# A change to a kernel

A Trainium2 kernel in Tile. Each change is traced through the code before it is run; then its result is given, and at the end why.

## The inputs

From the reference program:

~~~python
D_MODEL = 1024
BATCH = 1
SEQ = 512
DEPTH = 2
CTX_LEN = 256
GRID_W = 64
ROPE_THETA = 10000.0
NORM_EPS = 1e-6
QBLOCK = 128
HEAD_DIM = 64
GROUP_W = D_MODEL // 4
MIX_W = 4 * GROUP_W
A_HEADS = GROUP_W // HEAD_DIM
A_KV_HEADS = A_HEADS // 2
SSM_HEAD_DIM = 64
SSM_HEADS = GROUP_W // SSM_HEAD_DIM
SSM_STATE = 128
SSM_GROUPS = 2
SSM_CONV = 3
SSM_CHUNK = 64
SSM_CONV_CH = GROUP_W + 2 * SSM_GROUPS * SSM_STATE
C_HEADS = GROUP_W // HEAD_DIM
C_KV_HEADS = C_HEADS // 2
WINDOW = 128
MLA_HEADS = 4
MLA_V_DIM = GROUP_W // MLA_HEADS
MLA_NOPE = 64
MLA_ROPE = 32
MLA_Q_RANK = 192
MLA_KV_RANK = 128
D_FF = 2816
FFN_CONV = 3
A_COLS = (A_HEADS + 2 * A_KV_HEADS) * HEAD_DIM
B_COLS = GROUP_W + SSM_CONV_CH + 2 * SSM_HEADS
C_COLS = (C_HEADS + 2 * C_KV_HEADS) * HEAD_DIM
D_COLS = MLA_Q_RANK + MLA_KV_RANK + MLA_ROPE
IN_COLS = A_COLS + B_COLS + C_COLS + D_COLS
IN_SPLITS = [A_COLS, A_COLS + B_COLS, A_COLS + B_COLS + C_COLS]
~~~

The reference program's inputs, by name, type and shape:

~~~text
x: float32 [1, 512, 1024]
c: float32 [1, 1024]
ctx: float32 [1, 256, 1024]
c_ctx: float32 [1024]
norm1_w: float32 [2, 1024]
w_mod: float32 [2, 1024, 6144]
b_mod: float32 [2, 6144]
w_in: float32 [2, 1024, 2408]
attn_q_norm: float32 [2, 64]
attn_k_norm: float32 [2, 64]
ssm_conv_w: float32 [2, 768, 3]
ssm_conv_b: float32 [2, 768]
ssm_dt_bias: float32 [2, 2, 4]
ssm_a_log: float32 [2, 2, 4]
ssm_d: float32 [2, 4]
ssm_norm_w: float32 [2, 256]
win_sink: float32 [2, 4]
mla_q_norm: float32 [2, 192]
mla_w_uq: float32 [2, 192, 384]
mla_kv_norm: float32 [2, 128]
mla_w_ukv: float32 [2, 128, 512]
w_out: float32 [2, 1024, 1024]
norm2_w: float32 [2, 1024]
ffn_w_up: float32 [2, 1024, 5632]
ffn_conv_w: float32 [2, 2816, 3]
ffn_conv_b: float32 [2, 2816]
ffn_w_down: float32 [2, 2816, 1024]
final_norm_w: float32 [1024]
~~~

## The kernel

This version passes the check below. Parts that the changes do not touch are left out, as marked.

~~~python
from contextlib import ExitStack
import numpy as np
import concourse.bass as bass
import concourse.tile as tile
from concourse import mybir
from concourse._compat import with_exitstack
F32 = mybir.dt.float32
F32R = mybir.dt.float32r
BF16 = mybir.dt.bfloat16
I32 = mybir.dt.int32
AF = mybir.ActivationFunctionType
ALU = mybir.AluOpType
AX = mybir.AxisListType
D = 1024
SEQ = 512
CTX = 256
TOK = SEQ + CTX
DEPTH = 2
KD = D // 128
D_FF = 2816
NJ = D_FF // 128
HD = 64
GRID_W = 64
THETA = 10000.0
EPS = 1e-6
NEG = -1e30
QS = HD ** -0.5
DS = 96 ** -0.5
GROUPS = (2, 4, 6, 8, 10, 12, 14, 16, 19)
LOOK = 3
AHEAD = 10
NA, NC, NS = 0, 0, 12
WY = 4
WA, WC, WM, WD = 0.3, 0.3, 1.0, 1.0
N_S3 = 41
N_W4 = 16
N_TINY = 27
SD = (1, 3)
STEP = 256
NP1 = 8
WP = 0.3
WQ, DQ = 0, 0
V0, V1, HC = 3, 0, 12
TK = 2
POOLK = (1, 3, 5, 7)
UPS = [(j, i) for j in range(NJ) for i in (1, 0)]
LASTM = 4
HA, HB = 0, 2
H2 = [(slice(0, 256), 0), (slice(256, SEQ), 0)]
LAT = slice(0, SEQ)
CT = slice(SEQ, TOK)
SEG = [LAT, CT]
SEGW = [SEQ, CTX]
LC = [(LAT, 0), (CT, 1)]
PARTS = [
    ("n1", 8), ("n2", 8), ("bmod", 48), ("qn", 1), ("kn", 1), ("scw", 18), ("scb", 6), ("snw", 2),
    ("sd", 2), ("mqn", 2), ("mkn", 1), ("fcw", 66), ("fcb", 22), ("sink", 4), ("dtb", 8), ("alog", 8),
]
POFF = {}
_o = 0
for _n, _w in PARTS:
    POFF[_n] = (_o, _w)
    _o += _w
NPAR = _o
CONSTS = [("ident", 128), ("ones", 128), ("sel", 2), ("fnw", 8), ("cosA", 512), ("sinA", 512), ("cosM", 512),
          ("sinM", 512), ("uf", 128), ("ub", 128), ("bones", 128)]
N_CON0 = 266
COFF = {}
_o = 0
for _n, _w in CONSTS:
    COFF[_n] = (_o, _w)
    _o += _w
NCON = _o
SWAP16 = [(i + 16) % 32 for i in range(32)]
SWAP8 = [(i // 16) * 16 + (i + 8) % 16 for i in range(32)]
T_AQ, T_AK, T_CQ, T_CK, T_Z, T_X, T_B, T_C, T_DQ, T_DX, T_DKV = 0, 2, 3, 5, 6, 8, 10, 12, 14, 15, 16
NT_IN = 17
@with_exitstack
def trunk(ctx: ExitStack, tc: tile.TileContext, a, out):
    nc = tc.nc
    pe, act, dve, pool = nc.tensor, nc.scalar, nc.vector, nc.gpsimd
    P1 = ctx.enter_context(tc.tile_pool(name="keep", bufs=1))
    PW = ctx.enter_context(tc.tile_pool(name="work", bufs=2))
    PX = ctx.enter_context(tc.tile_pool(name="spill", bufs=1, space=bass.MemoryType.DRAM))
    xd = PX.tile([128, KD, TOK], F32, name="xd")
    PS = ctx.enter_context(tc.tile_pool(name="ps", bufs=2, space=bass.MemoryType.PSUM))
    def b2(name):
        return PS.tile([128, 1024], F32, tag="b2", name=name, bufs=2)
    def b1(name):
        return PS.tile([128, 512], F32, tag="b1", name=name, bufs=4)
    def acc(name, segs):
        return [b1(name)[:, 0:SEGW[s]] for s in segs]
    def acc2(name, segs):
        t = b2(name)
        return [t[:, SEG[s]] for s in segs]
    def s3(name, dt=F32, shape=(TOK,)):
        n = int(np.prod(shape))
        t = PW.tile([128, TOK], dt, tag="s3", name=name, bufs=N_S3)[:, :n]
        if len(shape) == 2:
            t = t.rearrange("p (a b) -> p a b", b=shape[1])
        elif len(shape) == 3:
            t = t.rearrange("p (a b c) -> p a b c", b=shape[1], c=shape[2])
        return t
    def w4(name, shape=(1024,), dt=F32R):
        n = int(np.prod(shape))
        t = PW.tile([128, 1024], dt, tag="w4", name=name, bufs=N_W4)[:, :n]
        if len(shape) == 2:
            t = t.rearrange("p (a b) -> p a b", b=shape[1])
        elif len(shape) == 3:
            t = t.rearrange("p (a b c) -> p a b c", b=shape[1], c=shape[2])
        return t
    def tiny(name, w=48):
        return PW.tile([128, 48], F32, tag="tiny", name=name, bufs=N_TINY)[:, :w]
    def mm(out, lhsT, rhs, start, stop, **kw):
        pe.matmul(out, lhsT, rhs, start=start, stop=stop, **kw)
    def split(hi, lo, src):
        act.copy(hi, src)
        dve.tensor_tensor(lo, src, hi.bitcast(F32), op=ALU.subtract)
    def psplit(hi, lo, src):
        act.copy(hi, src)
        pool.tensor_tensor(lo, src, hi.bitcast(F32), op=ALU.subtract)
    def run(*streams):
        live = [[g, w, 0.0] for g, w in streams]
        while live:
            s = min(live, key=lambda e: e[2])
            try:
                next(s[0])
                s[2] += 1.0 / s[1]
            except StopIteration:
                live.remove(s)
    def waits(n):
        for _ in range(n):
            yield
    def chain(*gens):
        for g in gens:
            yield from g
    x = []
    def get_x(src, sl=slice(0, TOK), new=True):
        if new:
            x[:] = [s3(f"x{m}") for m in range(KD)]
        for m in range(KD):
            nc.sync.dma_start(x[m][:, sl], src[:, m, sl])
    cT = P1.tile([128, KD, 2], F32, tag="cT", name="cT")
    con = P1.tile([128, NCON], F32, tag="con", name="con")
    par = [P1.tile([128, NPAR], F32, tag=f"par{l}", name=f"par{l}") for l in range(DEPTH)]
    cb = P1.tile([128, 3, 128], BF16, tag="cb", name="cb")
    nc.sync.dma_start(cT, a["cT"])
    nc.sync.dma_start(par[0], a["par"][0])
    nc.sync.dma_start(con[:, :N_CON0], a["con"][:, :N_CON0])
    def C(n):
        o, w = COFF[n]
        return con[:, o:o + w]
    def par_at(l, n, i=0, w=1):
        o, _ = POFF[n]
        return par[l][:, o + i:o + i + w]
    ident, ones, bones = C("ident"), C("ones"), C("bones")
    cact = P1.tile([128, KD, 32], F32, tag="cact", name="cact")
    dve.memset(cact, 0.0)
    act.activation(cact[:, :, 0:2], cT, AF.Silu)
    mod = [P1.tile([128, 2, 48], F32, tag=f"mod{l}", name=f"mod{l}") for l in range(DEPTH)]
    def mod_chunks(l, chs):
        for ch in chs:
            ps = b1("psm")
            for c in range(2):
                for q in range(2):
                    wm = w4("wm", (4, 256), F32)
                    nc.sync.dma_start(wm, a["wmod"][l, 2 * ch + c, q])
                    for g in range(4):
                        mm(ps[32 * g:32 * g + 32, 256 * c:256 * c + 256], cact[:, 4 * q + g, :], wm[:, g, :], q == 0, q == 1,
                           tile_position=(0, 32 * g))
                yield
            row = s3("mrow", F32, (512,))
            act.copy(row, ps)
            for i in range(4):
                mm(ps[:, 2 * i:2 * i + 2], row[:, 128 * i:128 * i + 128], C("sel"), True, True)
            dve.tensor_tensor(
                mod[l][:, :, 4 * ch:4 * ch + 4], ps[:, 0:8].rearrange("p (i t) -> p t i", t=2),
                par_at(l, "bmod", 4 * ch, 4).unsqueeze(1).to_broadcast([128, 2, 4]), op=ALU.add)
            yield
    def mod_pool(l, chs):
        for hc in [2 * ch + c for ch in chs for c in range(2)]:
            accs = s3("macc", F32, (2, 256))
            for q in range(2):
                wm = w4("wm", (4, 256), F32)
                nc.sync.dma_start(wm, a["wmod"][l, hc, q])
                for g in range(4):
                    first = q == 0 and g == 0
                    tmp = accs if first else s3("mtmp", F32, (2, 256))
                    for t in range(2):
                        pool.tensor_scalar(tmp[:, t], wm[:, g], cact[:, 4 * q + g, t:t + 1], 1.0, op0=ALU.mult, op1=ALU.mult)
                    if not first:
                        pool.tensor_tensor(accs, accs, tmp, op=ALU.add)
                    yield
            ps = b1("psm")
            for t in range(2):
                for i in range(2):
                    mm(ps[:, 2 * t + i:2 * t + i + 1], accs[:, t, 128 * i:128 * i + 128], ones[:, 0:1], True, True)
            dve.tensor_tensor(
                mod[l][:, :, 2 * hc:2 * hc + 2], ps[:, 0:4].rearrange("p (t i) -> p t i", i=2),
                par_at(l, "bmod", 2 * hc, 2).unsqueeze(1).to_broadcast([128, 2, 2]), op=ALU.add)
            yield
    def load_w(src, n=KD * 128):
        raw = w4("raw", (1024,), F32)[:, :n]
        nc.sync.dma_start(raw, src)
        hl = (w4("whi")[:, :n], w4("wlo")[:, :n])
        split(*hl, raw)
        return hl
    def rstd_steps(ps, n, w, y):
        v, t = tiny("nv", w), tiny("nt", w)
        dve.tensor_scalar(v, ps[:, :w], 1.0 / n, EPS, op0=ALU.mult, op1=ALU.add)
        yield
        dve.tensor_scalar(t.bitcast(I32), v.bitcast(I32), 1, None, op0=ALU.logical_shift_right)
        yield
        dve.tensor_scalar(y.bitcast(I32), t.bitcast(I32), -1.0, float(0x5F3759DF), op0=ALU.mult, op1=ALU.add)
        yield
        for _ in range(3):
            dve.scalar_tensor_tensor(t, y, -0.5, v, op0=ALU.mult, op1=ALU.mult)
            yield
            dve.tensor_tensor(t, t, y, op=ALU.mult)
            yield
            dve.scalar_tensor_tensor(y, t, 1.5, y, op0=ALU.add, op1=ALU.mult)
            yield
    def rstd_cols(ps, n, w):
        y = tiny("ny", w)
        for _ in rstd_steps(ps, n, w, y):
            pass
        return y
    def bcast(cols, segs, tiles, heads=1):
        for s, ps in zip(segs, tiles):
            for i in range(SEGW[s] // 128):
                for e in range(heads):
                    j = (SEG[s].start // 128 + i) * heads + e
                    n = 128 // heads
                    src, dst = cols[:, j:j + 1].to_broadcast([128, n]), ps[n * e:n * e + n, 128 * i:128 * i + 128]
                    if heads == 1:
                        pe.transpose(dst, src, ident)
                    else:
                        mm(dst, src, ident, True, True, tile_position=(0, n * e))
        return tiles
    def tok_sums(ps, sqs, segs, rhs, w=1):
        for s in segs:
            for j in range(SEG[s].start // 128, SEG[s].stop // 128):
                for i, (sq, r) in enumerate(sqs):
                    mm(ps[:, w * j:w * j + w], sq[:r, 128 * j:128 * j + 128], rhs[:r, :], i == 0, i == len(sqs) - 1)
    class Norm:
        def __init__(self, parts, mods=None, srcs=()):
            self.parts, self.mods, self.srcs, self.ps, self.hls = parts, mods, srcs, None, None
            self.sq, self.hi, self.lo, self.t, self.gens = {}, [], [], {}, []
        def prefetch(self):
            self.hls = [load_w(src) for src in self.srcs]
        def start(self, i, wait=0):
            self.gens.append(self.stats(i, wait))
        def tick(self, n=1):
            for _ in range(n):
                if self.gens and next(self.gens[0], self) is self:
                    self.gens.pop(0)
        def drain(self):
            while self.gens:
                self.tick()
        def square(self, m, sl, eng):
            n = m if m in (0, 7) else 9
            if n == 9:
                sq = s3("sq")
            else:
                if n not in self.sq:
                    self.sq[n] = s3(f"sq{n}")
                sq = self.sq[n]
            act.activation(sq[:, sl], x[m][:, sl], AF.Square)
            if n == 9:
                eng.tensor_tensor(self.sq[0][:, sl], self.sq[0][:, sl], sq[:, sl], op=ALU.add)
# ... lines 271 to 287 left out
        def scales(self, half):
            l, wname, isc, _ = self.mods
            if half == 0:
                self.sct = tiny("msc", 16).rearrange("p (s k) -> p s k", k=8)
            b = 4 * half
            dve.scalar_tensor_tensor(self.sct[:, :, b:b + 4], mod[l][:, :, isc * 8 + b:isc * 8 + b + 4], 1.0,
                                     par_at(l, wname, b, 4).unsqueeze(1).to_broadcast([128, 2, 4]),
                                     op0=ALU.add, op1=ALU.mult)
        def first(self, i, k):
            sl, s = self.parts[i]
            if i == 0 and k % 4 == 0:
                self.scales(k // 4)
            t = s3("ht")[:, :sl.stop - sl.start]
            dve.scalar_tensor_tensor(t, x[k][:, sl], self.sct[:, s, k:k + 1], self.ps[:, sl], op0=ALU.mult, op1=ALU.mult)
            self.t[i, k] = t
# ... lines 303 to 322 left out
    def first_item(norm, tiles, halfway=None):
        def load():
            if norm.hls is None:
                norm.prefetch()
            return norm.hls
# ... lines 328 to 373 left out
    def gemm(items):
        posts = []
        def step():
            for g in list(posts):
                if next(g, posts) is posts:
                    posts.remove(g)
        w = items[0][0]()
        for i, (_, begin, *late) in enumerate(items):
            late = late[0] if late else 0
            quanta, post = begin(w)
            for q, _ in enumerate(quanta):
                if q == late and i + 1 < len(items):
                    w = items[i + 1][0]()
                step()
# ... lines 388 to 407 left out
    def mixers(l, norm, halfway, mods):
        h = (norm.hi, norm.lo)
        wc = l < DEPTH - 1
        both = [0, 1]
        qsegs = both if wc else [0]
        QW = TOK if wc else SEQ
        def in_tile(t, segs, post, mw=128):
            def begin(hl):
                take, rest = post()
                return dense(take, hl, h, segs, mw, STEP), rest
            return (lambda: load_w(a["win"][l, t]), begin)
        def rope(dst, src, cos, sin, mask, rows=slice(0, 128)):
            sh = s3("rsh")
            dve.stream_shuffle(sh[rows, LAT], src[rows, LAT], mask)
            dve.tensor_tensor(dst[rows, LAT], src[rows, LAT], cos[rows], op=ALU.mult)
            pool.tensor_tensor(sh[rows, LAT], sh[rows, LAT], sin[rows], op=ALU.mult)
            dve.tensor_tensor(dst[rows, LAT], dst[rows, LAT], sh[rows, LAT], op=ALU.add)
        class Half:
            def __init__(self, prep, score, todo, vhl, yf, hh, tok0, sink, ctxq):
                self.__dict__.update(locals())
# ... lines 428 to 480 left out
        def values(hf):
            yp = b1("psy")
            vhl = hf.vhl()
            def pr(i, kt, c0, c1):
                if hf.ctxq:
                    return hf.pb[:, i, kt, c0:c1]
                return hf.pa[i][:, kt, c0:c1] if kt < 4 else hf.pb[:, i, kt - 4, c0:c1]
# ... lines 488 to 494 left out
            t = PW.tile([64, 256], F32, tag="yt", name="yt", bufs=1)
            act.copy(t, yp[64:128, 0:256])
            dve.tensor_tensor(hf.yf()[64 * hf.hh:64 * hf.hh + 64, hf.tok0:hf.tok0 + 256], yp[0:64, 0:256], t, op=ALU.add)
        def attention(halves):
            units = []
            for hf in halves:
                units += [(hf, 0)] if hf.ctxq else [(hf, 0), (hf, 1)]
            got = {}
            n = len(units)
            for i in range(n + LOOK + 1):
                for j in range(i, min(n, i + AHEAD + 1)):
                    units[j][0].prep()
                if i < n:
                    got[i] = scores(*units[i])
                j = i - LOOK - 1
                if j >= 0 and (j + 1 == n or units[j + 1][1] == 0):
                    values(units[j][0])
                j = i - LOOK
                if 0 <= j < n:
                    turn(*units[j], got.pop(j))
                yield
        ALL6 = [(j, j, 0, 256) for j in range(6)]
        CTX2 = [(0, 4, 0, 256), (1, 5, 0, 256)]
        def once(f):
            box = []
            def g():
                if not box:
                    box.append(f())
                return box[0]
            return g
        def gqa(q, k, vt, sinkp, banded, ys):
# ... lines 526 to 529 left out
            for kv in range(2):
                r0 = slice(64 * kv, 64 * kv + 64)
                def get_kv(r0=r0, kv=kv):
                    kh, kl = s3("kh", F32R), s3("kl", F32R)
                    for s0, n, d0 in kmap:
                        for r in (slice(0, 64), slice(64, 128)):
                            act.copy(kh[r, d0:d0 + n], k[r0, s0:s0 + n])
                        for r in (slice(0, 64), slice(64, 128)):
                            pool.tensor_tensor(kl[r, d0:d0 + n], k[r0, s0:s0 + n], kh[r0, d0:d0 + n].bitcast(F32),
                                              op=ALU.subtract)
                    vhl = s3("vhl", F32R, (6, 128))
                    psplit(vhl[:, :, 0:64], vhl[:, :, 64:128], vt[:, :, 64 * kv:64 * kv + 64])
                    ys.append(s3("yf"))
                    return kh, kl, vhl, ys[-1]
                get_kv = once(get_kv)
                for hh in range(2):
# ... lines 546 to 548 left out
                    def get_q(kv=kv, rh=rh, rl=rl):
                        qh = s3("qh", F32R)
                        act.copy(qh[rh, :QW], q[kv][rh, :QW])
                        pool.tensor_tensor(qh[rl, :QW], q[kv][rh, :QW], qh[rh, :QW].bitcast(F32), op=ALU.subtract)
                        return qh
                    get_q = once(get_q)
                    def prep(get_kv=get_kv, get_q=get_q):
                        get_kv()
                        get_q()
                    def sink(hd=hd):
                        return None if sinkp is None else (sinkp[0][:, hd:hd + 1], sinkp[1][:, hd:hd + 1])
                    def sc_mm(ps, q0, c0, w, masks=(), get_kv=get_kv, get_q=get_q, rh=rh):
                        kh, kl = get_kv()[:2]
                        qh = get_q()
                        qs = slice(q0, q0 + 128)
                        for o in range(0, w, 512):
                            n = min(512, w - o)
                            mm(ps[:, o:o + n], qh[:, qs], kh[:, c0 + o:c0 + o + n], True, False)
                            ms = [m for m in masks if o <= m[1] < o + n]
                            mm(ps[:, o:o + n], qh[rh, qs], kl[rh, c0 + o:c0 + o + n], False, not ms)
                            for i, (mi, mo) in enumerate(ms):
                                mm(ps[:, mo:mo + 128], cb[:, 0, :], cb[:, mi, :], False, i == len(ms) - 1)
                    def vhl(get_kv=get_kv):
                        return get_kv()[2]
                    def yf(get_kv=get_kv):
                        return get_kv()[3]
                    for hb in range(2):
# ... lines 576 to 597 left out
                        halves.append(Half(prep, score, todo, vhl, yf, hh, 256 * hb, sink, False))
                    if wc:
                        def score(ps, qi, sc_mm=sc_mm):
                            sc_mm(ps, 512 + 128 * qi, cpos, CTX)
                        halves.append(Half(prep, score, CTX2, vhl, yf, hh, SEQ, sink, True))
            return attention(halves)
        qn = tiny("qn", 1)
        dve.tensor_scalar(qn, par_at(l, "qn"), QS, None, op0=ALU.mult)
        def a_post(dst, w, segs):
            def post():
                sq, qw = s3("sq"), s3("qw")
                def take(s, p):
                    act.activation(sq[:, SEG[s]], p, AF.Square)
                    act.activation(qw[:, SEG[s]], p, AF.Copy, scale=w)
                return take, rest(sq, qw)
            def rest(sq, qw):
                pn = b1("psn")
                tok_sums(pn, [(sq, 128)], segs, bones[:, 0:128:64], 2)
                y = rstd_cols(pn, HD, 12 if len(segs) > 1 else 8)
                rope(dst, qw, C("cosA"), C("sinA"), SWAP16)
                yield
                yield
                rs = bcast(y, segs, acc2("psr", segs), 2)
                dve.tensor_tensor(dst[:, LAT], dst[:, LAT], rs[0], op=ALU.mult)
                if len(segs) > 1:
                    dve.tensor_tensor(dst[:, CT], qw[:, CT], rs[1], op=ALU.mult)
                yield
# ... lines 625 to 633 left out
            def load():
                if j == 0:
                    vta.append(s3("vta", F32, (6, 128)))
                    vtc.append(s3("vtc", F32, (6, 128)))
                    box[:] = [(k0, k1, load_w(a["wv"][l][:, 264 * k0:264 * k1], (k1 - k0) * 264))
                              for k0, k1 in ((0, 3), (3, 6), (6, 8))]
# ... lines 640 to 642 left out
                def quanta():
                    for k0, k1, hl in box:
                        for k in range(k0, k1):
                            wsl = slice((k - k0) * 264, (k - k0) * 264 + 264)
                            for jj, (hh, wi) in enumerate(((h[0], 0), (h[1], 0), (h[0], 1))):
                                mm(pv[:, 0:264], hh[k][:, sl], hl[wi][:, wsl], k == 0 and jj == 0,
                                   k == KD - 1 and jj == 2)
                        yield
                def post():
                    act.copy(vta[0][:, j, :], pv[:, 0:128])
                    act.copy(vtc[0][:, j, :], pv[:, 128:256])
                    dve.tensor_copy(dtr[:, j, :], pv[:, 256:264])
                    yield
# ... lines 656 to 658 left out
        def c_post(sc, segs, box):
            def post():
                dst = s3("cqk")
                box.append(dst)
                qw = s3("qw", F32, (SEQ,))
                def take(s, p):
                    act.activation(dst[:, CT] if s else qw, p, AF.Copy, scale=sc)
                return take, rest(dst, qw)
            def rest(dst, qw):
                rope(dst, qw, C("cosA"), C("sinA"), SWAP16)
                yield
            return post
# ... lines 671 to 673 left out
        def d_post(box, segs, r, then=None):
            def post():
                box.append(s3("dlow"))
                t = box[-1]
                def take(s, p):
                    act.copy(t[0:r, SEG[s]], p[0:r])
                return take, then() if then else iter(())
            return post
        def norm_split(srcs, n, segs, res):
            W = TOK if len(segs) > 1 else SEQ
# ... lines 684 to 703 left out
        def q_then():
            mqn = tiny("mqn", 2)
            dve.tensor_scalar(mqn, par_at(l, "mqn", 0, 2), DS, None, op0=ALU.mult)
            kr.append(s3("kr"))
            rr = slice(64, 96)
            rope(kr[0], dq[1], C("cosM"), C("sinM"), SWAP8, rr)
            act.copy(kr[0][rr, CT], dq[1][rr, CT])
            yield from norm_split([(dq[0], 128, mqn[:, 0:1]), (dq[1], 64, mqn[0:64, 1:2])], 192, qsegs, d_low)
        ckv = []
        def kv_then():
            yield from norm_split([(dkv[0], 128, par_at(l, "mkn"))], 128, both, ckv)
# ... lines 715 to 719 left out
        def x_post(i, segs):
            W = TOK if len(segs) > 1 else SEQ
            def post():
                c = s3("cv")
                def take(s, p):
                    b, e, w = SEG[s].start, SEG[s].stop, SEGW[s]
                    act.activation(c[:, b:e], p, AF.Identity, bias=hw[:, 18 + i:19 + i], scale=hw[:, 3 * i + 1:3 * i + 2])
                    dve.scalar_tensor_tensor(c[:, b + 1:e], p[:, 0:w - 1], hw[:, 3 * i:3 * i + 1], c[:, b + 1:e],
                                             op0=ALU.mult, op1=ALU.add)
                    dve.scalar_tensor_tensor(c[:, b:e - 1], p[:, 1:w], hw[:, 3 * i + 2:3 * i + 3], c[:, b:e - 1],
                                             op0=ALU.mult, op1=ALU.add)
                return take, rest(c)
            def rest(c):
                dst, th = s3(f"xbc{i}"), s3("th")
                xbc.append(dst)
                act.activation(th[:, :W], c[:, :W], AF.Tanh)
                dve.scalar_tensor_tensor(dst[:, :W], th[:, :W], 1.0, c[:, :W], op0=ALU.add, op1=ALU.mult)
                yield
            return post
        def z_post():
            zs.append(s3("zs"))
            zh, th = s3("zh"), s3("th")
            def take(s, p):
                act.activation(th[:, SEG[s]], p, AF.Tanh, scale=0.5)
                act.activation(zh[:, SEG[s]], p, AF.Copy, scale=0.5)
            return take, z_rest(zh, th)
        def z_rest(zh, th):
            dve.scalar_tensor_tensor(zs[-1][:, :QW], th[:, :QW], 1.0, zh[:, :QW], op0=ALU.add, op1=ALU.mult)
            yield
# ... lines 749 to 754 left out
        def c8(t):
            return t.rearrange("p (c e) -> p c e", e=8)
        def dch(t):
            return t.rearrange("p (d c h) -> p d c h", d=2, c=6)
        def cdh(t):
            return t.rearrange("p (c d h) -> p d c h", c=6, d=2)
        def col(t, d, c):
            return t[:, 24 * d + 4 * c:24 * d + 4 * c + 4]
        def scan():
            xs, bm, cm = xbc[0:2], xbc[2:4], xbc[4:6]
            v, e_, s_, r_, s2 = (tiny(n) for n in ("dtv", "dte", "dts", "dtp", "dt2"))
# ... lines 766 to 800 left out
            def xt(c):
                return xtk[c // 3][:, c % 3, :]
            def bt(c):
                return btk[c // 3][:, c % 3, :]
            def hs(c, d):
                return hin[2 * d + c // 3][:, c % 3, :]
# ... lines 807 to 840 left out
                    for hd in range(4):
                        pe.transpose(ps[:, 128 * hd:128 * hd + 128], col(cs, d, c)[:, hd:hd + 1].to_broadcast([128, 128]),
                                     ident)
                    ec = s3("ec", F32, (512,))
                    act.activation(ec, ps, AF.Exp)
                    ecs.append(ec)
                    z2 = z.rearrange("p h q -> p (h q)")
                    if d == 0:
                        dve.tensor_tensor(z2, z2, ps, op=ALU.add)
                    else:
                        for hd in range(4):
                            dve.scalar_tensor_tensor(z[:, hd, :], ps[:, 128 * hd:128 * hd + 128],
                                                     col(cs, d, c)[:, hd:hd + 1], neg, op0=ALU.subtract, op1=ALU.add)
                    act.activation(z2, z2, AF.Exp)
                    eng = dve if d else pool
                    eng.tensor_tensor(z, z, col(dtd, d, c).unsqueeze(2).to_broadcast([128, 4, 128]), op=ALU.mult)
                    wm_.append(z)
                return ecs, wm_
            def weights(c, ecs, wm_):
                sl = slice(128 * c, 128 * c + 128)
                dve.tensor_tensor(wm_[0], wm_[0], wm_[1], op=ALU.add)
                psg = b1("psg")
                for g in range(2):
                    mm(psg[:, 128 * g:128 * g + 128], bm[g][:, sl], cm[g][:, sl], True, True)
                for g in range(2):
                    dve.tensor_tensor(wm_[0][:, 2 * g:2 * g + 2, :], wm_[0][:, 2 * g:2 * g + 2, :],
                                      psg[:, 128 * g:128 * g + 128].unsqueeze(1).to_broadcast([128, 2, 128]), op=ALU.mult)
                for d in range(2):
                    for g in range(2):
                        e3 = ecs[d][:, 256 * g:256 * g + 256].rearrange("p (h q) -> p h q", q=128)
                        eng = dve if d else pool
                        eng.tensor_tensor(e3, e3, cm[g][:, sl].unsqueeze(1).to_broadcast([128, 2, 128]), op=ALU.mult)
            def outputs(c, ecs, wm_):
                sl = slice(128 * c, 128 * c + 128)
                yp = [b1("psyb") for _ in range(2)]
                for hd in range(4):
                    r = 64 * (hd % 2)
                    o = yp[hd // 2][r:r + 64, 0:128]
                    offs = [d for d in range(2) if c != (4, 5)[d]]
                    for i, d in enumerate(offs):
                        mm(o, hs(c, d)[:, 64 * hd:64 * hd + 64], ecs[d][:, 128 * hd:128 * hd + 128], i == 0,
                           False, tile_position=(0, r))
                    mm(o, xt(c)[:, 64 * hd:64 * hd + 64], wm_[0][:, hd, :], not offs, True, tile_position=(0, r))
                for t in range(2):
                    dve.scalar_tensor_tensor(y_b[t][:, sl], xs[t][:, sl], par_at(l, "sd", t), yp[t][:, 0:128],
                                             op0=ALU.mult, op1=ALU.add)
            seq = order if wc else order[2:]
            got = {}
            for i in range(5):
                pass_on(i)
                yield
                if i in SD:
                    got[SD.index(i)] = decays(seq[SD.index(i)])
                    yield
            for i in range(len(seq) + 2):
                if i < len(seq):
                    if i not in got:
                        got[i] = decays(seq[i])
                        yield
                if 0 <= i - 1 < len(seq):
                    weights(seq[i - 1], *got[i - 1])
                    yield
                if i >= 2:
                    outputs(seq[i - 2], *got.pop(i - 2))
                    yield
            sqs = []
            for t in range(2):
                dve.tensor_tensor(y_b[t][:, :QW], y_b[t][:, :QW], zs[t][:, :QW], op=ALU.mult)
                sq = s3("sq")
                act.activation(sq[:, :QW], y_b[t][:, :QW], AF.Square)
                sqs.append((sq, 128))
                yield
            yield
            pn = b1("psn")
            tok_sums(pn, sqs, qsegs, ones[:, 0:1])
            yield
            y = tiny("ny", QW // 128)
            for i, _ in enumerate(rstd_steps(pn, 256, QW // 128, y)):
                if i % 4 == 3:
                    yield
            yield
            rs = bcast(y, qsegs, acc("psr", qsegs))
            yield
            for t in range(2):
                for s, r in zip(qsegs, rs):
                    dve.scalar_tensor_tensor(y_b[t][:, SEG[s]], y_b[t][:, SEG[s]], par_at(l, "snw", t), r, op0=ALU.mult,
                                             op1=ALU.mult)
            yield
        y_d = []
        mla_halves = []
        def mla_prologue():
            wq = [w4("wq", (2, 512)) for _ in range(2)]
            for i, (r, nm) in enumerate(((128, "wuqa"), (64, "wuqb"))):
                wr = w4("raw", (1024,), F32)
                nc.sync.dma_start(wr[:r, :384], a[nm][l])
                split(wq[0][:r, i, :384], wq[1][:r, i, :384], wr[:r, :384])
            wr = w4("raw", (1024,), F32)
            nc.sync.dma_start(wr[:, :512], a["wukv"][l])
            wk = w4("wk", (2, 512))
            split(wk[:, 0], wk[:, 1], wr[:, :512])
            yield
            (ckh, ckl), cqs = ckv[0], d_low
            vd = [s3("vd", F32R, (6, 128)) for _ in range(4)]
            for j in range(6):
                ps = b1("psv")
                sl = slice(128 * j, 128 * j + 128)
                for jj, (hh, wi) in enumerate(((ckh, 0), (ckl, 0), (ckh, 1))):
                    mm(ps[:, 0:256], hh[:, sl], wk[:, wi, 256:512], jj == 0, jj == 2)
                for hd in range(4):
                    split(vd[hd][:, j, 0:64], vd[hd][:, j, 64:128], ps[:, 64 * hd:64 * hd + 64])
                yield
            def up_q(t):
                ps = acc("psq", qsegs)
                for i, r in ((0, 128), (1, 64)):
                    for jj, (wi, lo) in enumerate(((0, 0), (0, 1), (1, 0))):
                        for s, p in zip(qsegs, ps):
                            mm(p, wq[wi][:r, i, 128 * t:128 * t + 128], cqs[i][lo][:r, SEG[s]], i == 0 and jj == 0,
                               i == 1 and jj == 2)
                return ps
            ps = up_q(2)
            qr, qrw = s3("qr"), s3("qrw", F32, (SEQ,))
            act.copy(qrw, ps[0])
            rope(qr, qrw, C("cosM"), C("sinM"), SWAP8)
            if wc:
                act.copy(qr[:, CT], ps[1])
            yield
            halves = mla_halves
            for pr in range(2):
                def get_pair(pr=pr):
                    qps = up_q(pr)
                    r = []
                    for hh in range(2):
                        hd = 2 * pr + hh
                        rh = slice(64 * hh, 64 * hh + 64)
                        qh_, ql_ = s3("dqh", F32R), s3("dql", F32R)
                        for s, p in zip(qsegs, qps):
                            split(qh_[0:64, SEG[s]], ql_[0:64, SEG[s]], p[rh])
                        q4 = qr[32 * hd:32 * hd + 32, :QW]
                        act.copy(qh_[64:96, :QW], q4)
                        dve.tensor_tensor(ql_[64:96, :QW], q4, qh_[64:96, :QW].bitcast(F32), op=ALU.subtract)
                        r.append([qh_, ql_])
                    kps = acc("psk", both)
                    for jj, (wi, hh) in enumerate(((0, ckh), (0, ckl), (1, ckh))):
                        for s, p in zip(both, kps):
                            mm(p, wk[:, wi, 128 * pr:128 * pr + 128], hh[:, SEG[s]], jj == 0, jj == 2)
                    for hh in range(2):
                        rh = slice(64 * hh, 64 * hh + 64)
                        kh_, kl_ = s3("dkh", F32R), s3("dkl", F32R)
                        for s, p in zip(both, kps):
                            split(kh_[0:64, SEG[s]], kl_[0:64, SEG[s]], p[rh])
                        psplit(kh_[64:96], kl_[64:96], kr[0][64:96])
                        r[hh] += [kh_, kl_]
                    y_d.append(s3("yf"))
                    return r, y_d[-1]
                get_pair = once(get_pair)
                for hh in range(2):
                    hd = 2 * pr + hh
                    def sc_mm(ps, q0, segs, get_pair=get_pair, hh=hh):
                        qh_, ql_, kh_, kl_ = get_pair()[0][hh]
                        qs = slice(q0, q0 + 128)
                        for jj, (q_, k_) in enumerate(((qh_, kh_), (ql_, kh_), (qh_, kl_))):
                            for o, sl in segs:
                                mm(ps[:, o:o + sl.stop - sl.start], q_[0:96, qs], k_[0:96, sl], jj == 0, jj == 2)
                    def yf(get_pair=get_pair):
                        return get_pair()[1]
                    def vhl(hd=hd):
                        return vd[hd]
                    def no_sink():
                        return None
                    for hb in range(2):
                        def score(ps, qi, hb=hb, sc_mm=sc_mm):
                            sc_mm(ps, 256 * hb + 128 * qi, ((0, LAT), (512, CT)))
                            return TOK, 0
                        halves.append(Half(get_pair, score, ALL6, vhl, yf, hh, 256 * hb, no_sink, False))
                    if wc:
                        def score(ps, qi, sc_mm=sc_mm):
                            sc_mm(ps, 512 + 128 * qi, ((0, CT),))
                        halves.append(Half(get_pair, score, CTX2, vhl, yf, hh, SEQ, no_sink, True))
            yield
        nsink = tiny("nsink", 4)
        dve.tensor_scalar(nsink, par_at(l, "sink", 0, 4), -1.0, None, op0=ALU.mult)
        y_a, y_c = [], []
        run((gemm(a_items + v_items), 1.0))
        def some_mods(n):
            for _ in range(min(n, len(mods))):
                i, hc = mods.pop(0)
                yield from mod_chunks(i, [hc])
        run((gqa(aq, ak, vta[0], None, False, y_a), 1.0), (gemm(c_items), 0.3), (some_mods(NA), WA))
        run((gqa(cq, ck[0], vtc[0], (par_at(l, "sink", 0, 4), nsink), True, y_c), 1.0),
            (gemm(d_items + b_items), 1.5), (some_mods(NC), WC))
        yhi, ylo = [], []
        def y_split(ys):
            for y in ys:
                yhi.append(s3("yhi", F32R))
                ylo.append(s3("ylo", F32R))
                psplit(yhi[-1][:, :QW], ylo[-1][:, :QW], y[:, :QW])
                yield
        def late():
            yield from waits(WY)
            yield from y_split(y_a + y_b + y_c)
        run((chain(scan(), late()), 1.0), (chain(some_mods(NS), mla_prologue(), attention(mla_halves)), WM))
        for y in y_d:
            yhi.append(s3("yhi", F32R))
            ylo.append(s3("ylo", F32R))
            split(yhi[-1][:, :QW], ylo[-1][:, :QW], y[:, :QW])
        get_x(a["xT"] if l == 0 else xd, slice(0, QW))
        norm2 = Norm(LC if wc else H2, (l, "n2", 4, 3), [a["wup"][l, j, i] for j, i in UPS[:3]])
        def out_tile(m, hl, sl, s, tick=False):
            ps = b1("pso")[:, :sl.stop - sl.start]
            for k in range(KD):
                if tick:
                    norm2.tick()
                for j, (wi, hh) in enumerate(((0, yhi), (0, ylo), (1, yhi))):
                    mm(ps, hl[wi][:, k * 128:k * 128 + 128], hh[k][:, sl], k == 0 and j == 0, k == KD - 1 and j == 2)
            dve.scalar_tensor_tensor(x[m][:, sl], ps, mod[l][:, s, 16 + m:17 + m], x[m][:, sl], op0=ALU.mult, op1=ALU.add)
            norm2.square(m, sl, pool)
        hls = {}
        def get_hl(m):
            if m < KD and m not in hls:
                hls[m] = load_w(a["wout"][l, m])
        for m in range(LASTM):
            get_hl(m)
            get_hl(m + 1)
            for sl, s in (LC if wc else LC[:1]):
                out_tile(m, hls[m], sl, s)
        for m in range(LASTM, KD):
            get_hl(m)
        for i, (sl, s) in enumerate(norm2.parts):
            for m in range(LASTM, KD):
                out_tile(m, hls[m], sl, s, i > 0)
                if m == LASTM and i == 0:
                    norm2.prefetch()
            if i == 0:
                norm2.start(0, 4)
        return norm2
    def ffn(l, norm, nxt, pool_chs):
        wc = l < DEPTH - 1
        segs = [0, 1] if wc else [0]
        W = TOK if wc else SEQ
        h = (norm.hi, norm.lo)
        def down(us, hls, last):
            for ss in ([[p] for p in nxt.parts] if last else [LC[:len(segs)]]):
                for m in range(KD):
                    if last:
                        ps = [b1("psd")[:, :ss[0][0].stop - ss[0][0].start]]
                    else:
                        ps = acc2("psd", segs)
                    if last:
                        nxt.tick(TK)
                    for i, u in enumerate(us):
                        for j, (wi, ui) in enumerate(((0, 0), (0, 1), (1, 0))):
                            for (sl, _), p in zip(ss, ps):
                                mm(p, hls[i][wi][:, 128 * m:128 * m + 128], u[ui][:, sl], i == 0 and j == 0,
                                   i == len(us) - 1 and j == 2)
                    for (sl, s), p in zip(ss, ps):
                        dve.scalar_tensor_tensor(x[m][:, sl], p, mod[l][:, s, 40 + m:41 + m], x[m][:, sl],
                                                 op0=ALU.mult, op1=ALU.add)
                        if last:
                            nxt.square(m, sl, pool)
                    if last and m == 0 and sl.start == 0:
                        nxt.prefetch()
                    yield
                if last and ss[0][0].start == 0:
                    nxt.start(0, 2)
        us, cs, hls = [], {}, {}
        def gate(j):
            def post():
                c = s3("fc")
                cs[j] = c
                def take(s, p):
                    b, e, w = SEG[s].start, SEG[s].stop, SEGW[s]
                    act.activation(c[:, b:e], p, AF.Identity, bias=par_at(l, "fcb", j),
                                   scale=par_at(l, "fcw", 3 * j + 1))
                    dve.scalar_tensor_tensor(c[:, b + 1:e], p[:, 0:w - 1], par_at(l, "fcw", 3 * j), c[:, b + 1:e],
                                             op0=ALU.mult, op1=ALU.add)
                    dve.scalar_tensor_tensor(c[:, b:e - 1], p[:, 1:w], par_at(l, "fcw", 3 * j + 2), c[:, b:e - 1],
                                             op0=ALU.mult, op1=ALU.add)
                return take, rest(c)
            def rest(c):
                act.activation(c[:, :W], c[:, :W], AF.Silu)
                yield
            return post
        def up(j):
            def post():
                def take(s, p):
                    c = cs[j][:, SEG[s]]
                    dve.tensor_tensor(c, c, p, op=ALU.mult)
                return take, rest()
            def rest():
                c = cs.pop(j)
                u = (s3("uhi", F32R), s3("ulo", F32R))
                split(u[0][:, :W], u[1][:, :W], c[:, :W])
                us.append(u)
                yield
            return post
        def up_item(j, i, post):
            def begin(hl):
                take, rest = post()
                return dense(take, hl, h, segs), rest
            return (lambda: load_w(a["wup"][l, j, i])), begin
        def down_item(j0, j1):
            def load():
                return [load_w(a["wdn"][l, j]) for j in range(j0, j1)]
            def begin(hls):
                return down(us[j0:j1], hls, j1 == NJ), iter(())
            return load, begin
        def post_of(j, i):
            return gate(j) if i else up(j)
        items = [first_item(norm, [(segs, post_of(j, i)) for j, i in UPS[:3]])]
        start = 0
        for j, i in UPS[3:]:
            items.append(up_item(j, i, post_of(j, i)))
            if i == 0 and j in GROUPS:
                items.append(down_item(start, j))
                start = j
        items.append(down_item(start, NJ))
        run((gemm(items), 1.0), (mod_pool(l + 1, pool_chs), WP))
    def first_srcs(l):
        return [a["win"][l, t] for t in (T_AQ, T_AQ + 1, T_AK)]
    norm = Norm(LC, (0, "n1", 1, 0), first_srcs(0))
    chunks = mod_chunks(0, (2, 0, 3, 1))
    def one(n=1):
        for _ in range(3 * n):
            next(chunks)
    def ctx_sq():
        for m in range(KD):
            norm.square(m, CT, dve)
    x[:] = [s3(f"x{m}") for m in range(KD)]
    if V0 == 0:
        one(2)
        get_x(a["xT"], LAT, False)
    elif V0 == 1:
        one()
        get_x(a["xT"], LAT, False)
        one()
    elif V0 == 2:
        get_x(a["xT"], LAT, False)
        one(2)
    elif V0 == 3:
        one()
        get_x(a["xT"], LAT, False)
    if V1 == 0:
        norm.prefetch()
    for m in range(KD):
        norm.square(m, LAT, dve)
    norm.start(0)
    norm.drain()
    if V1 == 1:
        norm.prefetch()
    if V0 == 3:
        one()
    if V1 == 2:
        norm.prefetch()
    get_x(a["xT"], CT, False)
    ctx_sq()
    norm.start(1)
    def halfway(k):
        if k == HA:
            for _ in range(3):
                next(chunks)
        if k == HB:
            for _ in chunks:
                pass
            for t, src in ((con[:, N_CON0:], a["con"][:, N_CON0:]), (cb, a["cb"]), (par[1], a["par"][1])):
                t0 = t[:, 0, 0:1] if t is cb else t[:, 0:1]
                dve.tensor_copy(t0, mod[0][:, 0, HC:HC + 1])
                nc.sync.dma_start(t, src)
    for l in range(DEPTH):
        if l:
            for m in range(KD):
                nc.sync.dma_start(xd[:, m, LAT], x[m][:, LAT])
        mods = [(l, ch) for ch in range(4, 12)] if l == 0 else [(l, ch) for ch in range(12 - NP1, 12)]
        pool_chs = [2, 3, 0, 1, *range(4, 12 - NP1)] if l + 1 < DEPTH else []
        norm = mixers(l, norm, None if l else halfway, mods)
        nxt = Norm(LC, (l + 1, "n1", 1, 0), first_srcs(l + 1)) if l + 1 < DEPTH else Norm(H2)
        ffn(l, norm, nxt, pool_chs)
        norm = nxt
    for i, (sl, _) in enumerate(norm.parts):
        norm.drain()
        if i == 0:
            norm.start(1)
        for m in range(0, KD, 2):
            norm.tick(4)
            o = s3("o", F32, (2, CTX))
            for e in range(2):
                dve.scalar_tensor_tensor(o[:, e], x[m + e][:, sl], C("fnw")[:, m + e:m + e + 1], norm.ps[:, sl],
                                         op0=ALU.mult, op1=ALU.mult)
            nc.sync.dma_start(out[m:m + 2, :, sl].rearrange("m p t -> p m t"), o)
def _tables(n, rot_dim):
    rows = n // GRID_W
    row = np.repeat(np.arange(rows, dtype=np.float32), GRID_W)
    col = np.tile(np.arange(GRID_W, dtype=np.float32), rows)
    half = rot_dim // 2
    inv = np.power(np.float32(THETA), -np.arange(0, half, 2, dtype=np.float32) / np.float32(half)).astype(np.float32)
    ar, ac = row[:, None] * inv[None, :], col[:, None] * inv[None, :]
    ang = np.concatenate([ar, ar, ac, ac], axis=-1).astype(np.float32)
    q = rot_dim // 4
    sign = np.where((np.arange(rot_dim) // q) % 2 == 0, -1.0, 1.0).astype(np.float32)
    return np.cos(ang).T.astype(np.float32), (np.sin(ang) * sign).T.astype(np.float32)
def _layout(inp):
    g = {k: np.asarray(v) for k, v in inp.items()}
    f = np.float32
    o = {}
    L = DEPTH
    def kt(w):
        return w.reshape(L, w.shape[1] // 128, 128, w.shape[2])
# ... lines 1247 to 1267 left out
    def put(n, arr):
        b, wd = POFF[n]
        p[:, :, b:b + wd] = arr
    def cols_(arr):
        return arr.reshape(L, -1, 128).transpose(0, 2, 1)
# ... lines 1273 to 1275 left out
    put("qn", np.tile(g["attn_q_norm"], (1, 2))[..., None])
    put("kn", np.tile(g["attn_k_norm"], (1, 2))[..., None])
# ... lines 1278 to 1292 left out
    def putc(n, arr):
        b, wd = COFF[n]
        c[:, b:b + wd] = arr
    ca, sa = _tables(SEQ, HD)
    cm, sm = _tables(SEQ, 32)
    putc("cosA", np.tile(ca, (2, 1)))
    putc("sinA", np.tile(sa, (2, 1)))
    putc("cosM", np.tile(cm, (4, 1)))
    putc("sinM", np.tile(sm, (4, 1)))
# ... lines 1302 to 1321 left out
def kernel(**inputs):
# ... lines 1323 to 1327 left out
    for n, v in lay.items():
        arrays[f"in_{n}_dram"] = v
        a[n] = nc.dram_tensor(f"in_{n}_dram", v.shape, mybir.dt.from_np(v.dtype), kind="ExternalInput").ap()
    out = nc.dram_tensor("out_0_dram", (KD, 128, SEQ), F32, kind="ExternalOutput").ap()
# ... lines 1332 to 1337 left out
~~~

## The check

Each version is built for the chip and then run in the instruction-level simulator with its race detector on. The run must end, and the outputs must be finite and agree with the reference within bounds. A version can fail by a data race, a semaphore race, a deadlock, NaN or inf, wrong values, a read of memory that it has not written, or a refusal by the build. The simulator fills memory that was never written with NaN and refuses most reads of bytes that still belong to an earlier tile. Tile gives a tile its slot at its first write; tiles of one tag take their slots in the order in which the code first writes them, while other ready work may be reordered; a deadlock over slots is found when the kernel is built.

## Change 1, to the kernel above

~~~diff
--- before.py
+++ after.py
@@ -37,8 +37,8 @@
 N_TINY = 27
 SD = (1, 3)
 STEP = 256
-NP1 = 8
-WP = 0.3
+NP1 = 0
+WP = 0.9
 WQ, DQ = 0, 0
 V0, V1, HC = 3, 0, 12
 TK = 2
~~~

### Trace

1. The diff has one hunk in the constants.
   - `NP1 = 8` becomes `0`. For l = 1, `mods` goes from chunks 4..11 to `range(12, 12)`, which is empty. `pool_chs` at l = 0 goes from `[2, 3, 0, 1]` to those four plus 4..11.
   - `WP = 0.3` becomes `0.9`, the weight of `mod_pool` in ffn(0).
   - Tags touched are s3 (41 slots), w4 (16), b1 (4), and the contents of mod[1].

2. Is every column of mod[1] still written? `mod_pool` takes `hc in [2 * ch + c ...]`, so 12 chunks give hc 0..23. Each writes columns 2hc and 2hc+1, which covers 0..47. The weight slice `a["wmod"][l, hc, q]` is the same block that `mod_chunks` reads as `2 * ch + c`. The bias comes from par[1], loaded in `halfway` during layer 0. Gate, shift and scale columns 16..47 are first read in layer 1, after `run(...)` in ffn(0) has exhausted both streams. The values are right.

3. Do chunks 2 and 3 still precede `scales` of the next norm? Before, there were 8 hc × 9 = 72 steps at 0.3, ending at 240 units. Now there are 24 × 9 = 216 steps at 0.9, also 240. Chunks 2 and 3 end after 36 steps, at 40 units, where they used to need 120. They come earlier, so nothing is read too soon.

4. Does ffn(0) need more slots? At any code point one macc, one mtmp and one wm are live, as before. psm now appears from about unit 9, possibly inside `first_item` (partly left out). psm is filled from macc and evacuated by one dve instruction in the same step. If all four b1 slots are held, it takes the next one freed and returns it without needing a later b1 tile. Of the s3 tiles only macc is held across steps, one slot. No cycle shows here.

5. Next, mixers(1). The stream is `chain(some_mods(NS), mla_prologue(), attention(mla_halves))` at weight 1.0 beside `scan()` at 1.0. Before, `some_mods(12)` ran 8 chunks × 3 yields = 24 steps before MLA began. Now `min(n, len(mods))` is 0, so MLA starts at once. Layer 0 keeps its 24 steps.

6. MLA by hand in layer 1: the prologue yields after the weights (1), six blocks of the vd tiles (7), qr (8), and the end (9). Attention's first step is the 10th. There, `for j in range(i, min(n, i + AHEAD + 1))` preps units 0..10. A pair has 2 heads × 2 halves × 2 = 8 units, so units 8..10 belong to pair 1 and both pairs are built in that step. Each pair writes dqh, dql, dkh, dkl for two heads, so two pairs make 16 s3 tiles.

7. Live s3 tiles as pair 1 is completed:
   - pairs 16, vd 4, qr 1, kr 1
   - ckv hi and lo 2, d_low 4 (`norm_split` is partly left out, so their tag is taken as s3)
   - y_a 2 and y_c 2, kept until `late()` after scan
   - xbc 6 and zs 2

   The sum is 16+4+1+1+2+4+4+6+2 = 40 of 41, with none of scan's own tiles included. yf is not counted, since its first write comes later in `values`.

8. How far is scan by its tenth step? The unseen preamble makes the exact place unknown. The printed part is five `pass_on` steps with two `decays` at `SD = (1, 3)`, 7 steps in all. Scan holds xtk 2, btk 2 and hin up to 4 (tags left out, shapes fitting s3), and each `decays` leaves 2 z and 2 ec. Even xtk and btk alone give 44. With hin and two decays the total is about 56.

9. Could reordering free slots? Tiles of a tag are first written in code order. xbc, xtk, btk and hin are released by `weights` and `outputs` of all four chunks, and those need z and ec tiles that come later in s3 order than the pair tiles. Pair 0 is released only after its last score matmul, and any s3 tiles its scores and probabilities take are also later. y_a and y_c wait for yhi/ylo, later still. A dk tile of pair 1 therefore waits on tiles whose release needs tiles queued behind it, which is a cycle.

10. Why did the passing version close? With 24 extra steps, attention's first step fell at the 34th. Layer 1 scan has 7 + 10 steps (four chunks) plus about 10 tail steps and the preamble. By then decays, xtk, btk, hin and most of xbc were dead. The removed delay kept the two peaks apart.

11. Weighing: arithmetic, ordering of mod[1] and the ffn slots hold. The risk is s3 in mixers(1), where MLA's 16 operand tiles now meet the scan's live set, well above 41. Some tags sit in unseen lines, which leaves a little doubt. The forecast is a slot deadlock found at build.

Verdict before the run: it deadlocks (chance of passing: 12 in 100).

### Result

The version deadlocked.

~~~text
DeadlockException: Deadlock detected!
Tile pss_14650 (needed by I-14651, InstMatmult from kernel.py::115) is waiting for a slot of tag 'b2' of pool 'ps' (bufs=2); all of that tag's slots are held by pss_14586, pss_14618.
Tile dkh_14577 (needed by I-14583, InstTensorCopy from kernel.py::120) is waiting for a slot of tag 's3' of pool 'work' (bufs=41); all of that tag's slots are held by btk_14293, btk_14294, dkh_14525, dkh_14533, dkh_14569, dkl_14526, dkl_14534, dkl_14570, dqh_14505, dqh_14511, dqh_14549, dqh_14555, dql_14506, dql_14512, dql_14550, dql_14556, ec_14479, ec_14490, hin_14295, hin_14296, hin_14298, kr_12976, vd_14306, vd_14307, vd_14308, vd_14309, xbc0_13444, xbc1_13602, xbc2_13793, xbc3_13962, xbc4_14035, xbc5_14112, xtk_14291, xtk_14292, yf_11930, yf_11946, yf_12721, yf_12745, z_14472, zs_14116, z [cut]
If the tiles on a line above must be live at the same time, raise bufs= for their tag or give some of them another tag.
  line 1332, in kernel: with tile.TileContext(nc, schedule_with_timeline_sim=True) as tc:
~~~

## Trying a fix

Step 9 found this cycle: `dkh_14577` is pair 1's last `dkh`, refused by all 41 s3 slots; the printed, cut list includes `btk`, `hin` and `xbc`. The b2 line, `pss_14650`, is likely downstream. `NP1 = 0` removed layer 1's 24-step delay; a repair must restore that spacing.

~~~diff
--- before.py
+++ after.py
@@ -1039,5 +1039,6 @@
             yield from waits(WY)
             yield from y_split(y_a + y_b + y_c)
-        run((chain(scan(), late()), 1.0), (chain(some_mods(NS), mla_prologue(), attention(mla_halves)), WM))
+        run((chain(scan(), late()), 1.0),
+            (chain(some_mods(NS), waits(24 if l else 0), mla_prologue(), attention(mla_halves)), WM))
         for y in y_d:
             yhi.append(s3("yhi", F32R))
~~~

In layer 1, 24 empty yields replace the 8 chunks × 3 yields that `some_mods(NS)` made, so the MLA tiles regain their former place in code order against `scan()`. The `mrow`, `wm` and `psm` tiles are absent, which only lowers demand. Layer 0 is unchanged. The remaining risk is the longer `mod_pool` stream in `ffn(0)`, with more `macc` and `psm` tiles among unseen lines; the message names none of those, so it weighs little. Chance of passing: 91 in 100.

The patched version passed the check.

The pass confirms that layer 1's lost delay was the fault; on a chip the patched version was not run. The patch cures it: MLA's tiles follow the early scan in code order again, with `N_S3` unchanged. It gives up MLA's immediate start from step 5, but keeps the chunks in `mod_pool`. That 24 is the least wait is not shown. Calling `b2` downstream guessed at left-out lines. The try's "a repair must restore that spacing" is too strict: the message also offers more slots or another tag, and `AHEAD`, which sets how early pair 1 is built, is another place. None of these was tested.

## Why change 1 failed

The rule, given with the check, is that tiles of one tag are first written in code order, so a tile without a slot also holds up the later tiles whose work would free one. Before the change, layer 1's `some_mods(NS)` put its yields ahead of `mla_prologue()`, and the scan's peak had passed before attention built both pairs. The patch restores that pacing; it does not reduce the tiles that either stream needs.

On a chip. The build stops while the instructions are being ordered, so no program exists and nothing reaches a chip.

The trace in hindsight. Steps 5 and 6 decided it: the lost 24 yields, and both pairs prepared in attention's first step.

Step 7 is false in "The sum is 16+4+1+1+2+4+4+6+2 = 40 of 41". `up_q(1)`, the `kps` matmuls and the `q4` reads come before the second head's dk tiles and are the last readers of `d_low`, `ckv` and `qr`. None of those appears in the holder list, of which 40 of the 41 names are printed whole. Without those 7 the sum is 33.

Step 8 therefore errs in "Even xtk and btk alone give 44", which is 37. Its "about 56" becomes 45 with 4 `hin` and one `decays`, or 49 with two. Both still exceed 41. The list shows 3 `hin` and 2 `ec`, which fits one `decays`.

The result settles that `xtk`, `btk`, `hin` and `z` use `s3`, which steps 8 and 9 guessed from left-out lines. Step 9 is false in counting `btk` among the tiles released by `weights` and `outputs`: neither printed function calls `bt(c)`, so its readers are in left-out lines.

To carry over. When a change empties a stream that runs ahead of another consumer in an interleaved schedule, count the yields it supplied and re-add the live tiles of the shared tag at the consumer's new first step. Drop tiles whose last reader can run without a tile that comes later in that order.
